# A change to a kernel

A Trainium2 kernel in raw Bass. Each change is traced through the code before it is run; then its result is given, and at the end why.

## The inputs

From the reference program:

~~~python
D_MODEL = 1024
BATCH = 1
SEQ = 1024
DEPTH = 1
DEC_BATCH = 8
DEC_SEQ = 1
PAST_LEN = 512
PAGE_SIZE = 128
BR_WIDTH = 512
N_BRANCH = 4
DN_HEADS = 4
DN_DK = 128
DN_DV = 128
DN_QKV = 2 * DN_HEADS * DN_DK + DN_HEADS * DN_DV
DN_CHUNK = 64
CONV_W = 4
LRU_WIDTH = 512
LRU_BLOCKS = 8
LRU_BW = LRU_WIDTH // LRU_BLOCKS
LRU_C = 8.0
FOX_HEADS = 4
FOX_HD = 128
Q_BLOCK = 128
FOX_F_BIAS = 3.0
MEM_TOKENS = 256
MEM_HEADS = 4
MEM_HD = 128
EPS = 1e-6
F32 = jnp.float32
IN_SIZES = (
    DN_QKV, DN_HEADS * DN_DV, DN_HEADS, DN_HEADS,
    LRU_WIDTH, LRU_WIDTH,
    FOX_HEADS * FOX_HD, FOX_HEADS * FOX_HD, FOX_HEADS * FOX_HD, FOX_HEADS, FOX_HEADS * FOX_HD,
    MEM_HEADS * MEM_HD, MEM_HEADS * MEM_HD,
    N_BRANCH * D_MODEL)
IN_OFFSETS = tuple(int(o) for o in np.cumsum(IN_SIZES)[:-1])
N_IN = int(sum(IN_SIZES))
FOX_F_OFF = int(sum(IN_SIZES[:9]))
kernel_name = 'hybrid_gdn_rglru_fox_mem_step'
~~~

The reference program's inputs, by name, type and shape:

~~~text
x_prompt: float32 [1, 1024, 1024]
x_sample: float32 [8, 1, 1024]
cache_fox_k: float32 [1, 40, 128, 4, 128]
cache_fox_v: float32 [1, 40, 128, 4, 128]
cache_fox_logf: float32 [1, 40, 128, 4]
cache_mem_k: float32 [1, 8, 256, 4, 128]
cache_mem_v: float32 [1, 8, 256, 4, 128]
state_dn: float32 [1, 8, 4, 128, 128]
state_dn_conv: float32 [1, 8, 3, 1536]
state_lru_h: float32 [1, 8, 512]
state_lru_conv: float32 [1, 8, 3, 512]
page_table: int32 [8, 4]
mem_prompt: float32 [1, 256, 1024]
norm_w: float32 [1, 1024]
w_in: float32 [1, 1024, 10252]
b_in: float32 [1, 10252]
dn_conv_w: float32 [1, 4, 1536]
dn_A_log: float32 [1, 4]
dn_dt_bias: float32 [1, 4]
dn_onorm_w: float32 [1, 128]
lru_conv_w: float32 [1, 4, 512]
lru_conv_b: float32 [1, 512]
lru_w_r: float32 [1, 8, 64, 64]
lru_b_r: float32 [1, 512]
lru_w_i: float32 [1, 8, 64, 64]
lru_b_i: float32 [1, 512]
lru_lambda: float32 [1, 512]
fox_qn_w: float32 [1, 128]
fox_kn_w: float32 [1, 128]
mem_norm_w: float32 [1, 1024]
w_mem_kv: float32 [1, 1024, 1024]
mem_qn_w: float32 [1, 128]
mem_kn_w: float32 [1, 128]
w_branch: float32 [1, 4, 512, 1024]
w_out: float32 [1, 1024, 1024]
~~~

## The kernel

This version passes the check below. Parts that the changes do not touch are left out, as marked.

~~~python
from contextlib import ExitStack, contextmanager
import concourse.bass as bass
from concourse import mybir
F32 = mybir.dt.float32
F32R = mybir.dt.float32r
I32 = mybir.dt.int32
I8 = mybir.dt.int8
ALU = mybir.AluOpType
ACT = mybir.ActivationFunctionType
AX = mybir.AxisListType
P = 128
D = 1024
# ... lines 13 to 15 left out
TOK = SEQ + NB
# ... lines 17 to 88 left out
class Kernel:
# ... lines 90 to 152 left out
    def gate_buffer(self, name):
        at = self.nc.sbuf_base
        with self.nc.sbuf_tensor(name, [P, H, TOK], F32) as G:
            yield G, self.rounded(name + "_r", at)
# ... lines 157 to 160 left out
    def G(self, eng):
# ... lines 162 to 477 left out
        K.left, K.first_tiles = left, two_tiles
class SmallColumns:
# ... lines 480 to 484 left out
        self.K = K
# ... lines 486 to 529 left out
        K, VT, EX, rows_out = self.K, self.VT, self.EX, self.N["rows_out"]
# ... lines 531 to 548 left out
        act.activation(self.WH, self.W[:], ACT.Identity).then_inc(N["split"], 1)
        act.activation(self.FAC[:], self.FAC[:], ACT.Exp).then_inc(N["split"], 1)
    def act_logits(self, act):
        N, col = self.N, self.col
        act.wait_ge(N["done"], 1)
        act.wait_ge(N["split"], 5)
        act.activation(self.Z.rearrange("p (a b) -> p a b", a=3), self.K.ps[0:2 * self.M, 3:6, 0:G3], ACT.Identity,
                       scale=col[:, 3:4], bias=col[:, 4:5]).then_inc(N["z"], 1)
    def act_values(self, act):
        N, DNB = self.N, self.DNB
        act.wait_ge(N["t1"], 1)
        act.activation(self.U[:], self.T1[:], ACT.Exp).then_inc(N["u"], 1)
        act.wait_ge(N["val"], 1)
        act.activation(self.K.TK[:, :, 2], self.VT[:, 0:TT8, DNB:DNB + 4], ACT.Exp)
        act.activation(self.EX[:], self.VT[0:NB, TT8], ACT.Exp).then_inc(N["beta"], 1)
    def act_turned(self, act):
        N = self.N
        act.wait_ge(N["cum"], 1)
        act.activation(self.K.TK[:, :, 0:2], self.sums.rearrange("p t (x h) -> p t x h", x=2), ACT.Identity
                       ).then_inc(N["moved"], 1)
        act.wait_ge(N["rowT"], 1)
        act.activation(self.ROWS[:], self.rows, ACT.Identity).then_inc(N["out"], 1)
    def dve_split(self, dve):
        N, col = self.N, self.col
        v = self.K.V(dve)
        dve.wait_ge(N["prep"], 5)
        dve.wait_ge(N["split"], 2)
        dve.tensor_tensor(self.WL, self.W[:], self.WH.bitcast(F32), ALU.subtract).then_inc(N["split"], 1)
        dve.scalar_tensor_tensor(col[:, 4:5], col[:, 0:1], col[:, 3:4], col[:, 1:2], ALU.mult, ALU.add
                                 ).then_inc(N["split"], 1)
        dve.tensor_scalar(self.FAC[:], self.FAC[:], -1.0, None, ALU.mult).then_inc(N["split"], 1)
        dve.wait_ge(N["split"], 5)
    def dve_values(self, dve):
        N, T, T1, VT, PRE, FF = self.N, self.T, self.T1, self.VT, self.PRE, self.FF
        v = self.K.V(dve)
        flat = lambda x: x[:].rearrange("p t c -> p (t c)")
        dve.wait_ge(N["tr"], 1)
        v.step(dve.tensor_reduce(T[:, 0:TT8], self.turned[:, 0:TT8].rearrange("p t (x c) -> p t c x", x=2),
                                 AX.X, ALU.add))
        v.do(dve.tensor_reduce(T[0:NB, TT8], self.turned[0:NB, TT8].rearrange("p (x c) -> p c x", x=2),
                               AX.X, ALU.add))
        v.do(dve.tensor_scalar(flat(T1), flat(T), -1.0, None, ALU.mult))
        dve.tensor_tensor(flat(T1), flat(T1), flat(T), ALU.min).then_inc(N["t1"], 1)
        dve.wait_ge(N["u"], 1)
        log1p_exp(v, flat(T), flat(self.U), flat(self.S), flat(self.S2), flat(VT))
        dve.tensor_tensor(VT[:], VT[:], self.FAC[:].unsqueeze(1).broadcast_to([P, TT8 + 1, self.M]), ALU.mult
                          ).then_inc(N["val"], 1)
        for t in range(1, TT8):
            dve.wait_ge(N["val"], t)
            dve.tensor_tensor(PRE[:, t], PRE[:, t - 1], VT[:, t - 1, FF:FF + 4], ALU.add).then_inc(N["val"], 1)
    def pe_logits(self, pe):
        K, N = self.K, self.N
        pe.wait_ge(N["split"], 3)
        for k in range(KD):
            for n, x in enumerate((K.hH, K.hL)):
                for g in range(3):
                    last = pe.matmul(K.ps[0:2 * self.M, 3 + g, 0:G3], self.WHL[:, k], x[:, k, g * G3:(g + 1) * G3],
                                     start=(k == 0 and n == 0), stop=(k == KD - 1 and n == 1))
        last.then_inc(N["done"], 1)
    def pe_turn(self, pe):
        K, N, M = self.K, self.N, self.M
        pe.wait_ge(N["z"], 1)
        for t in range(TT8):
            pe.transpose(self.turned[:, t], self.Z[:, t * P:(t + 1) * P], K.ident[0:2 * M, 0:2 * M])
        pe.transpose(self.turned[0:NB, TT8], self.Z[:, SEQ:TOK], K.ident[0:2 * M, 0:2 * M]).then_inc(N["tr"], 1)
    def pe_sums(self, pe):
        N, VT, FF = self.N, self.VT, self.FF
        pe.wait_ge(N["val"], TT8)
        pe.matmul(self.sums, self.TRI[:], VT[:, 0:TT8, 0:2 * H], start=True, stop=False)
        pe.matmul(self.sums[:, :, FF:FF + H], self.ALL[:], self.PRE[:], start=False, stop=True).then_inc(N["cum"], 1)
    def pe_rows(self, pe):
        K, N = self.K, self.N
        pe.wait_ge(N["moved"], 1)
        pe.wait_ge(N["beta"], 1)
        pe.transpose(self.rows, K.TK[:].rearrange("p t x h -> p (t x h)"), K.ident[:]).then_inc(N["rowT"], 1)
    def pe_step(self, pe, j, k):
        if (j, k) == (4, 1):
            pe.wait_ge(*self.K.emptied(3))
# ... lines 627 to 635 stand in the diff
class SquareSums:
    def __init__(self, K, sb, tag, src, SUM, bank):
        self.K, self.src, self.SUM, self.bank = K, src, SUM, bank
        self.T = sb(tag + "_squares", [P, 2, H * P])
        self.turned, self.squared, self.summed = (K.sem(tag + x) for x in ("_sq_turned", "_squared", "_sq_summed"))
    def pe(self, pe, x):
        j, half = x // 2, x % 2
        if x:
            pe.wait_ge(self.squared, x)
        for y in range(H):
            t = H * half + y
            last = pe.transpose(self.K.ps[:, self.bank, y * P:(y + 1) * P], self.src(j)[:, t * P:(t + 1) * P],
                                self.K.ident[:])
        last.then_inc(self.turned, 1)
    def act(self, act, x):
        act.wait_ge(self.turned, x + 1)
        if x >= 2:
            act.wait_ge(self.summed, x - 1)
        act.activation(self.T[:, x % 2], self.K.ps[:, self.bank], ACT.Square).then_inc(self.squared, 1)
    def dve(self, dve, x):
        dve.wait_ge(self.squared, x + 1)
        dve.tensor_reduce(self.SUM[:, H * x:H * x + H], heads(self.T[:, x % 2]), AX.X, ALU.add
                          ).then_inc(self.summed, 1)
def conv_tiles(K, t0, n, name, states, par, silu, OUT, tag, tail, masks=None, squares=0, sums=None, small=False, side=None,
               first_tiles=None):
    nc = K.nc
    PAD = CONV - 1
    taps = PROW[name]
    end_lo = t0 + n + 2
    before, block = K.left, K.block
    K.stores(tag)
    XL, conv = tail.XL, tail.conv
    with ExitStack() as c:
        sb = lambda n_, s, d=F32: c.enter_context(nc.sbuf_tensor(tag + n_, s, d))
        XI = sb("_in", [P, 2, PAD + TOK])
        TH = sb("_th", [P, 2, TOK]) if silu else None
        norms = SquareSums(K, sb, tag, OUT, sums, 6) if squares else None
        padded, th, fin = (K.sem(tag + x) for x in ("_padded", "_tanh", "_silu"))
        def tap(j, t):
            return par[:, taps + j * n + t:taps + j * n + t + 1]
        small = SmallColumns(K, lambda n_, s, d=F32: c.enter_context(nc.sbuf_tensor(n_, s, d))) if small else None
        if True:
            @block.sync
            def _(sp):
                if small:
                    K.loads(sp, t0 + 3)
                    small.sync_loads(sp)
                    K.loads(sp, t0 + 9)
                    small.sync_stores(sp)
                if side:
                    side.conv_sync(sp)
                K.loads(sp, t0 + n + 2)
            @block.gpsimd
            def _(pool):
                before(pool)
                if small:
                    small.pool(pool)
                if side:
                    side.conv_pool(pool)
                pool.memset(XI[:, :, 0:PAD], 0.0).then_inc(padded, 1)
                if masks:
                    for x in range(15):
                        K.split_lo(pool, min(t0 + 3 + x, t0 + n))
                        masks.part(pool, x)
                K.split_lo(pool, end_lo)
            @block.scalar
            def _(act):
                if side:
                    side.conv_act(act)
                for j in range(n + 1):
                    if j < n:
                        t = t0 + j
                        K.split_hi(act, min(t + 2, end_lo))
                        if j == 0:
                            before(act)
                        if 3 <= j < squares + 3:
                            norms.act(act, 2 * (j - 3))
                            norms.act(act, 2 * (j - 3) + 1)
# ... lines 714 to 806 left out
        K.left = left
# ... lines 808 to 810 left out
        self.K, self.n, self.outs = K, n, (prompt_out, sample_out)
# ... lines 812 to 815 left out
        K = self.K
# ... lines 817 to 828 left out
        K = self.K
# ... lines 830 to 833 left out
class Side:
    def left(self, eng): pass
    def sync_first(self, sp): pass
    def sync_part(self, sp, j): pass
    def sync_last(self, sp): pass
    def sync_stores(self, sp): pass
    def pool_first(self, pool): pass
    def pool_part(self, pool, j): pass
    def act_first(self, act): pass
    def act_before(self, act, j): pass
    def act_after(self, act, j): pass
    def act_last(self, act): pass
    def dve_first(self, dve): pass
    def dve_part(self, dve, j): pass
    def dve_last(self, dve): pass
    def pe_part(self, pe, j, k): pass
    def pe_last(self, pe): pass
def gate_branch(K, t0, name, G, tag, side=None, spill=None, fetch=None, fresh=False,
                next_by_dve=False, then=None):
    nc = K.nc
    before, block = K.left, K.block
    slot = (lambda j: j % 2) if spill is not None else (lambda j: j)
    with ExitStack() as c:
# ... lines 857 to 860 left out
        if True:
            @block.sync
            def _(sp):
                def put(j):
                    sp.wait_ge(silu, j + 1)
                    sp.dma_start(spill[j], G[:, slot(j)]).then_inc(out[j % 2], 16)
# ... lines 867 to 894 left out
            def _(act):
                K.split_hi(act, t0 + 2)
                for j in range(4):
# ... lines 898 to 906 left out
                    act.activation(G[:, slot(j)].rearrange("p (a b) -> p a b", a=3), K.psum(t), ACT.Identity,
# ... lines 908 to 916 left out
                    act.activation(TH[:], G[:, slot(j)], ACT.Tanh).then_inc(th, 1)
# ... lines 918 to 922 left out
            def _(dve):
# ... lines 924 to 926 left out
                for j in range(4):
# ... lines 928 to 933 left out
                    g = G[:, slot(j)]
# ... lines 935 to 954 left out
        K.left = left
class BranchIn:
    FIRST, COUNT = 0, H
    def __init__(self, K, tag, gate, SRC, LO, loaded=None):
        self.G, self.H = gate
# ... lines 960 to 963 left out
    def dve_product(self, dve, j):
# ... lines 965 to 967 left out
        dve.tensor_tensor(src, self.piece(self.G, j), src, ALU.mult).then_inc(self.prod, 1)
# ... lines 969 to 983 left out
    def __init__(self, K, sb, t0, n, br, here, first=False, prepared=False, nxt=None, fetch=None,
                 late=None, begun=False, ahead=False):
        self.late, self.begun, self.ahead = late, begun, ahead
        self.K, self.t0, self.n, self.br, self.here = K, t0, n, br, here
        self.first, self.prepared, self.nxt, self.fetch = first, prepared, nxt, fetch
        self.before = K.left
# ... lines 990 to 1001 left out
        K = self.K
# ... lines 1003 to 1021 left out
        K, t0 = self.K, self.t0
# ... lines 1023 to 1042 left out
        K, NT, TH = self.K, self.NT, self.TH
# ... lines 1044 to 1073 left out
        K = self.K
# ... lines 1075 to 1114 left out
        K.left = left
def merge_and_output(K, t0, br, here):
# ... lines 1117 to 1119 left out
    K.y_out = [K.sem(f"y_out{q}") for q in range(NX)]
# ... lines 1121 to 1123 left out
    with ExitStack() as c:
# ... lines 1125 to 1130 left out
        RAW = [nc.alloc_sbuf_tensor_at("o_w_raw", [P, KD, HALF], F32, offset=at)[:], half(br.G[:])]
# ... lines 1132 to 1268 left out
        pool.wait_ge(self.made, self.n)
    def part(self, pool, x):
        if x == 14:
            for M, fill, op, other, pattern, mul in (
                    (self.NEGM, 0.0, ALU.is_ge, NEG, [[1, P]], -1),
                    (self.STR, -1.0, ALU.is_gt, 0.0, [[1, P]], -1),
                    (self.SEL, 1.0, ALU.is_ge, 0.0, [[0, P]], 1)):
                self.step(pool, pool.memset(M[:], fill))
                self.step(pool, pool.affine_select(out=M[:], in_=M[:], compare_op=op, fill=other,
                                                   base=1 - P if M is self.SEL else 0, pattern=pattern,
                                                   channel_multiplier=mul))
            return
        l, lower = x // 2, x % 2 == 0
        s = 1 << l
        M = self.LO if lower else self.UP
        self.step(pool, pool.memset(M[:, l], 0))
        v = M[:, l].rearrange("p (b r) -> p b r", r=2 * s)
        v = v[:, :, 0:s] if lower else v[:, :, s:2 * s]
        self.step(pool, pool.memset(v, 1))
        for base, mul in (((-s, 1), (2 * s - 1, -1)) if lower else ((0, 1), (s - 1, -1))):
            self.step(pool, pool.affine_select(out=v, in_=v, compare_op=ALU.is_ge, fill=0, base=base,
                                               pattern=[[-2 * s * mul, P // (2 * s)], [0, s]],
                                               channel_multiplier=mul))
class UnitFactors(Side):
    N_SUMS = 2 * H * TT8
    def __init__(self, K, kept, c, sums):
        nc = K.nc
        n = self.N_SUMS
        self.sums = sums
        self.K = K
        self.RN, self.GC = kept
        self.rows_in = K.sem("dn_rows_in")
        tmp = lambda n_, s: c.enter_context(nc.sbuf_tensor("u" + n_, s, F32))
        self.SS, self.TM, self.RB = tmp("_ss", [P, n]), tmp("_tm", [P, n]), tmp("_rows_in", [P, 2, H, TT8])
        self.ROWS = tmp("_rows", [n, P])
        self.DS, self.DR, self.DM = (tmp(x, [NB, 2, H]) for x in ("_d_ss", "_d_rn", "_d_tm"))
        self.N = {x: K.sem("unit_" + x) for x in ("read", "rn", "tr", "moved", "out", "d_tr", "d_sq", "d_rows")}
    def sync_part(self, sp, j):
        K, N = self.K, self.N
        if j == 0:
            sp.wait_ge(N["moved"], 1)
            sp.dma_start(K.d_unit.rearrange("x (t p) -> (x t) p", p=P), self.ROWS[:]).then_inc(N["out"], 16)
        if j == 1:
            sp.wait_ge(N["d_rows"], 2)
            sp.dma_start(K.d_qk.rearrange("r b h d -> b r h d"), self.R[:]).then_inc(N["out"], 16)
    def load_rows(self, sp, ch):
        K, cols = self.K, slice(ch * CH, (ch + 1) * CH)
        for q, src in enumerate((K.d_rows[ch, 0], K.d_unit[0:H, cols], K.d_unit[H:2 * H, cols])):
            sp.dma_start(self.GC[:, q], src.unsqueeze(0).broadcast_to([P, H, CH])
                         ).then_inc(self.rows_in, 16)
    def sync_last(self, sp):
        sp.wait_ge(self.N["out"], 32)
        self.load_rows(sp, 0)
    def dve_first(self, dve):
        K, N = self.K, self.N
        v = K.V(dve)
        flat = lambda x: x[:].rearrange("p r h t -> p (r h t)")
        half = self.N_SUMS // 2
        dve.tensor_scalar(self.SS[:], self.sums[:], EPS, None, ALU.add).then_inc(N["read"], 1)
        dve.wait_ge(N["read"], 1)
        rsqrt(v, self.SS[:], flat(self.RN), self.TM[:])
        v.do(dve.tensor_scalar(self.RN[:, 0], self.RN[:, 0], SCALE, None, ALU.mult))
        v.step(dve.tensor_copy(K.vdec[:], K.merged[:, H:2 * H, SEQ:TOK]))
        v.step(dve.tensor_copy(self.RB[:, 0], self.RN[:, 0]))
        dve.tensor_tensor(self.RB[:, 1], self.RN[:, 1], K.TK[:, :, 2].rearrange("p t h -> p h t"), ALU.mult
                          ).then_inc(N["rn"], 1)
    def dve_part(self, dve, j):
        if j != 1:
            return
        K, N, R, DS, DR, DM = self.K, self.N, self.R, self.DS, self.DR, self.DM
        v = K.V(dve)
        flat = lambda x: x[:].rearrange("b r h -> b (r h)")
        dve.wait_ge(N["d_sq"], 2)
        v.do(dve.tensor_reduce(DS[:], R[:], AX.X, ALU.add))
        v.do(dve.tensor_scalar(DS[:], DS[:], EPS, None, ALU.add))
        rsqrt(v, flat(DS), flat(DR), flat(DM))
        v.do(dve.tensor_scalar(DR[:, 0], DR[:, 0], SCALE, None, ALU.mult))
        for r in range(2):
            dve.tensor_tensor(R[:, r], heads(K.ps[0:NB, 7 - r]), DR[:, r].unsqueeze(2).broadcast_to([NB, H, P]),
# ... lines 1348 to 1358 stand in the diff
                    last = pe.transpose(K.ps[0:NB, 7 - r, h * P:(h + 1) * P], x[:, h, SEQ:TOK], K.ident[:])
                last.then_inc(N["d_tr"], 1)
    def act_before(self, act, j):
        K, N = self.K, self.N
        if j == 1:
            act.wait_ge(N["tr"], 1)
            act.activation(self.ROWS[:], K.ps[0:self.N_SUMS, 7, 0:P], ACT.Identity).then_inc(N["moved"], 1)
            for r in range(2):
                act.wait_ge(N["d_tr"], r + 1)
                act.activation(self.R[:, r], heads(K.ps[0:NB, 7 - r]), ACT.Square).then_inc(N["d_sq"], 1)
class DeltaOut:
    def __init__(self, K, sb):
        self.GATE, self.KN = sb("d_gate", [P, 2, TOK]), sb("d_kn", [P, H, P])
        self.spilled = [K.sem(f"dn_gate_out{q}") for q in range(2)]
        self.n = [0, 0]
    def sync_end(self, sp):
        for q in range(2):
            sp.wait_ge(self.spilled[q], 16 * self.n[q])
        sp.wait_ge(self.state_stored, 16)
class UnitsAndMemory(UnitFactors):
    def __init__(self, K, kept, c, tail, t_kv, sums):
        super().__init__(K, kept, c, sums)
        self.tail = tail
        tmp = lambda n_, s: c.enter_context(K.nc.sbuf_tensor("y" + n_, s, F32))
        self.GZ = tmp("_z_slots", [P, 2, TOK])
        self.X = tmp("_x", [P, 2, D])
        self.MH, self.ML = (c.enter_context(K.nc.sbuf_tensor(x, [P, KD, MEM], F32R)) for x in ("memH", "memL"))
        self.KV = tmp("_kv", [P, 2 * H, MEM])
        self.SQ = self.KV[:, 0:H].rearrange("p h m -> p (h m)")
        self.R = self.KV[0:NB, H:2 * H].rearrange("b h m -> b (h m)").rearrange("b (r h d) -> b r h d", r=2, h=H)
        self.M = [tmp(x, [P, 2]) for x in ("_ss", "_rs", "_tm")]
        self.Y = {x: K.sem("mem_" + x) for x in ("in", "sq", "scaled", "tr", "hi", "lo")}
        for x, q in ((2, 2), (3, 3), (6, 2), (7, 3)):
            K.raw_of[t_kv + x] = (q, self.X[:, q - 2].rearrange("p (k c) -> p k c", k=KD))
            if x < 4:
                K.raw_free[t_kv + x] = (self.Y["tr"], KD)
        self.w = lambda k: K.par[:, PROW["mem_norm_w"] + k:PROW["mem_norm_w"] + k + 1]
    def sync_first(self, sp):
        for t in range(2):
            sp.dma_start(self.X[:, t], self.K.i["mem_prompt"][0, t * P:(t + 1) * P]).then_inc(self.Y["in"], 16)
    def act_before(self, act, j):
        super().act_before(act, j)
        Y = self.Y
        if j == 0:
            act.wait_ge(Y["in"], 32)
            for t in range(2):
                act.activation(self.SQ, self.X[:, t], ACT.Square, accum_out=self.M[0][:, t:t + 1]
                               ).then_inc(Y["sq"], 1)
                act.wait_ge(Y["sq"], t + 1)
        if j == 2:
            for k in range(KD):
                act.wait_ge(Y["tr"], k + 1)
                act.activation(self.MH[:, k], self.K.ps[:, 6 + k % 2, 0:MEM], ACT.Identity, scale=self.w(k)
                               ).then_inc(Y["hi"], 1)
        if j == 3:
            self.tail.act(act, 2)
    def sync_stores(self, sp):
        self.tail.sync(sp)
    def left(self, eng):
        eng.wait_ge(self.N["out"], 32)
        eng.wait_ge(self.Y["lo"], KD)
        eng.wait_ge(self.tail.stored, 32)
    def dve_part(self, dve, j):
        super().dve_part(dve, j)
        K, Y = self.K, self.Y
        SS, RS, TM = self.M
        v = K.V(dve)
        if j == 0:
            dve.wait_ge(Y["sq"], 2)
            v.do(dve.tensor_scalar(SS[:], SS[:], 1.0 / D, EPS, ALU.mult, ALU.add))
            rsqrt(v, SS[:], RS[:], TM[:])
            for t in range(2):
                dve.tensor_scalar(self.X[:, t], self.X[:, t], RS[:, t:t + 1], None, ALU.mult
                                  ).then_inc(Y["scaled"], 1)
        if j == 2:
            for k in range(KD):
                dve.wait_ge(Y["hi"], k + 1)
                dve.scalar_tensor_tensor(self.ML[:, k], K.ps[:, 6 + k % 2, 0:MEM], self.w(k),
                                         self.MH[:, k].bitcast(F32), ALU.mult, ALU.subtract).then_inc(Y["lo"], 1)
# ... lines 1438 to 1453 left out
def delta_rule(K, masks, units, out, t0, t_kv):
# ... lines 1455 to 1458 left out
    with ExitStack() as c:
# ... lines 1460 to 1485 left out
        class FirstChunk(Side):
            def late_pe(self, pe, j, k): pass
# ... lines 1488 to 1492 left out
            def late_dve(self, dve): pass
# ... lines 1494 to 1498 left out
        before = K.left
        K.stores("dn")
        state_stored = K.stored
        if True:
# ... lines 1503 to 1527 left out
            def _(pool):
                g = K.G(pool)
# ... lines 1530 to 1725 left out
            def _(pe):
                def bulk(t, k):
# ... lines 1728 to 1813 left out
                for k in range(8):
                    bulk(t0, k)
# ... lines 1816 to 1827 left out
                for ch in range(NCH):
                    for s in range(SLOTS):
# ... lines 1830 to 1848 left out
                        bulk(tile_of(ch, s), s % 8)
                for k in range(8):
                    bulk(END - 1, k)
# ... lines 1852 to 1863 left out
        K.left = left
        out.state_stored = state_stored
class DeltaDecode(Side):
# ... lines 1867 to 1869 left out
        self.K = K
# ... lines 1871 to 1900 left out
    def pool_part(self, pool, j):
        K, N, SD, ADD, UU = self.K, self.N, self.SD, self.ADD, self.UU
        wide = lambda ap: ap.unsqueeze(2).broadcast_to([P, H, P])
        for b in self.POOL_AT[j]:
# ... lines 1905 to 1907 left out
            g = K.G(pool)
# ... lines 1909 to 1915 left out
        K, N, SK, UU, T, SD = self.K, self.N, self.SK, self.UU, self.T, self.SD
# ... lines 1917 to 1939 left out
        K, N = self.K, self.N
# ... lines 1941 to 1948 left out
        K, N = self.K, self.N
# ... lines 1950 to 1958 left out
        K, N = self.K, self.N
# ... lines 1960 to 1969 left out
        self.K, self.tail = K, tail
# ... lines 1971 to 1982 left out
        K = self.K
# ... lines 1984 to 1996 left out
        K = self.K
# ... lines 1998 to 2001 left out
        K, N = self.K, self.N
# ... lines 2003 to 2018 left out
        K, N = self.K, self.N
# ... lines 2020 to 2027 left out
        K, N = self.K, self.N
# ... lines 2029 to 2050 left out
        K, N = self.K, self.N
# ... lines 2052 to 2062 left out
        K, N, A, U = self.K, self.N, self.A, self.U
# ... lines 2064 to 2085 left out
    def __init__(self, K, tag, at=None):
        self.K, self.tag, self.at = K, tag, at or {}
# ... lines 2088 to 2099 left out
        K = self.K
# ... lines 2101 to 2112 left out
        K = self.K
# ... lines 2114 to 2120 left out
def project_tiles(K, t0, n, row, DST, tag, x=None, cols=TOK, turns=None, rows=None, stores=(), RQ=None,
                  preload=True, side=None, late=None, ready=None, first=None, settle=None,
                  fresh=None, early=(), by_dve=False, turned_first=False,
                  begun=False, ahead=False):
# ... lines 2125 to 2128 left out
    before, block = K.left, K.block
# ... lines 2130 to 2222 left out
                    def meanwhile(k, j=j, todo=todo, begin=begin):
                        if j == 0 and k == 0:
                            if ready:
                                pe.wait_ge(*ready)
                        if 0 <= k - begin < len(todo):
                            turns.pe(pe, todo[k - begin])
                        if late:
                            late.late_pe(pe, j, k)
                        if RQ is not None and j >= 1 and k in (4, 6):
                            if k == 4:
                                pe.wait_ge(*K.emptied(t0 + j - 1))
                            norms.pe(pe, 2 * (j - 1) + (k - 4) // 2)
                    K.project(pe, t0 + j, xH, xL, groups=3 if row is not None else 1,
                              cols=G3 if row is not None else cols, meanwhile=meanwhile)
            @block.vector
            def _(dve):
                v = K.V(dve)
                if by_dve:
                    dve.wait_ge(K.w_lo, K.at_lo)
                    K.split_lo(dve, end)
                if side or rows is not None or RQ is not None:
                    before(dve)
                if side:
                    for j in range(n):
                        if j == n - 1:
                            K.low_part(dve, side.lent)
                        side.dve_part(dve, j)
                if rows is not None:
                    v.step(dve.memset(SS[:], 1.0))
                    v.do(dve.memset(T[:], 1.0))
                    for j, m in enumerate(sizes):
                        dve.wait_ge(turns.moved, after[j])
                        v.do(dve.tensor_tensor(T[0:m], row_list[j], row_list[j], ALU.mult))
                        v.do(dve.tensor_reduce(SS[0:m, j], T[0:m], AX.X, ALU.add))
                    v.do(dve.tensor_scalar(SS[:], SS[:], 1.0 / P, EPS, ALU.mult, ALU.add))
                    rsqrt(v, flat(SS), flat(RN), flat(TM))
                    for j, m in enumerate(sizes):
                        v.do(dve.tensor_tensor(row_list[j], row_list[j],
                                               RN[0:m, j].unsqueeze(2).broadcast_to([m, H, P]), ALU.mult))
                        dve.tensor_tensor(row_list[j], row_list[j], norm[0:m].unsqueeze(1).broadcast_to([m, H, P]),
                                          ALU.mult).then_inc(turns.normed, 1)
                if RQ is not None:
                    for x in range(2 * n):
                        norms.dve(dve, x)
                    dve.wait_ge(norms.summed, 2 * n)
                    v.do(dve.tensor_scalar(flat(QS), flat(QS), 1.0 / P, EPS, ALU.mult, ALU.add))
                    rsqrt(v, flat(QS), flat(RQ), flat(QM))
                    v.do(dve.tensor_scalar(flat(RQ), flat(RQ), SCALE, None, ALU.mult))
                if late:
                    late.late_dve(dve)
        stored, n_stored, v_n = K.stored, K.n_stored, K.v_n[0]
        def left(eng):
            if fresh is not None:
                before(eng)
            eng.wait_ge(*K.emptied(end - 1))
            if turns:
                eng.wait_ge(turns.moved, len(turns.turns))
            if rows is not None:
                eng.wait_ge(turns.normed, len(rows[0]))
            if RQ is not None:
                eng.wait_ge(K.v_sem, v_n)
            if stores or side:
                eng.wait_ge(stored, n_stored)
            if side:
                side.left(eng)
            if late:
                late.late_left(eng)
        K.left = left
        if RQ is not None:
            K.last_norms = lambda pe, x: norms.pe(pe, 2 * (n - 1) + x)
class GateBulk:
    def __init__(self, K, sb, tag, t0, n, slots):
        self.K, self.t0, self.n, self.slots = K, t0, n, slots
        self.GATE = sb("_gate", [P, slots, TOK])
        self.spilled = [K.sem(f"{tag}_gate_out{q}") for q in range(slots)]
    def act(self, act, t):
        K, j, q = self.K, t - self.t0, (t - self.t0) % self.slots
        act.wait_ge(K.tile_done, t + 1)
# ... lines 2301 to 2306 stand in the diff
        sp.wait_ge(*K.emptied(t))
        sp.dma_start(K.d_gate[K.gate_of[t]], self.GATE[:, q]).then_inc(self.spilled[q], 16)
    def left(self, eng):
        for q in range(self.slots):
            eng.wait_ge(self.spilled[q], 16 * len(range(q, self.n, self.slots)))
class SiluBulk:
    def __init__(self, K, sb, tag, t0, name, G):
        self.K, self.t0, self.name, self.G = K, t0, name, G
        self.TH = sb("_gth", [P, TOK])
        self.th, self.silu = K.sem(tag + "_gth"), K.sem(tag + "_silu")
    def act(self, act, t):
        K, G, j = self.K, self.G, t - self.t0
        act.wait_ge(K.tile_done, t + 1)
# ... lines 2320 to 2325 stand in the diff
        act.activation(self.TH[:], G[:, j], ACT.Tanh).then_inc(self.th, 1)
    def dve(self, dve, t):
        j = t - self.t0
        dve.wait_ge(self.th, j + 1)
        dve.scalar_tensor_tensor(self.G[:, j], self.TH[:], 1.0, self.G[:, j], ALU.add, ALU.mult).then_inc(self.silu, 1)
    def sync(self, sp, t): pass
    def left(self, eng):
        eng.wait_ge(self.silu, 4)
def attend(K, KT, V, RQ, Q, tag, fox, t0, nt, new_bulk, turned, branch=None):
    nc, i = K.nc, K.i
# ... lines 2336 to 2342 stand in the diff
    halves = [(n, a, min(512, nb[n] * P - a)) for n in range(len(its)) for a in range(0, nb[n] * P, 512)]
    half_of = [[x for x in range(len(halves)) if halves[x][0] == n] for n in range(len(its))]
    W = SEQ if fox else MEM
    NP = PAGES if fox else MEM // P
    PW = NP * P
    R = NB * H
    END = t0 + nt
    PARTS = 2 * len(its)
    steps = [(t0 + j, k) for j in range(nt) for k in range(KD)]
    lead, steps = steps[:LEAD], steps[LEAD:]
    steps_at = [steps[x * len(steps) // PARTS:(x + 1) * len(steps) // PARTS] for x in range(PARTS)]
    begun_at = [[t for t, k in steps_at[2 * n] + steps_at[2 * n + 1] if k == 0] for n in range(len(its))]
    ended_at = [[t for t, k in x if k == KD - 1] for x in steps_at]
    if fox:
        KEYS, LOGF, MAX, EXP, TURN, LAST = (3, 4, 5, 6, 7, 11, 12, 13), 14, 15, 16, 17, 31
        VALUES = (19, 20, 21, 22, 23, 27, 28, 29)
    else:
        KEYS, LOGF, MAX, EXP, TURN, LAST = (4, 6, 8, 10, 12, 14, 16, 18), 19, 19, 20, 21, 31
        VALUES = (22, 23, 24, 25, 26, 27, 28, 29)
    ready_at = {TT8 * (j + 1) + 4: j for j in range(H - 1)} if branch else {}
    keys_at = {n: b for b, n in enumerate(KEYS)}
    values_at = {n: b for b, n in enumerate(VALUES)}
    with ExitStack() as c:
        sb = lambda n_, s, d=F32: c.enter_context(nc.sbuf_tensor(tag + n_, s, d))
        bulk = new_bulk(sb)
        LG = sb("_logits", [P, NL, W])
        PT = sb("_pT", [P, 2, UB, P])
        OQ = sb("_o_rows", [P, 2, P])
        NM, RS = sb("_negmax", [P, 4]), sb("_sum", [P, 4])
        if fox:
            C, PG, c_in, pg_in, drained = fox
        N = {x: K.sem(tag + "_" + x) for x in ("rel", "s", "lg", "max", "exp", "rs", "pT",
                                               "pTe", "v", "od", "b", "oe")}
        KV = sb("_kv", [P, 2, NP, H, P])
        QB = sb("_qb", [P, H * P])
        QS, QN, QM = sb("_qs", [NB, H]), sb("_qn", [NB, H]), sb("_qm", [NB, H])
        SB = sb("_scores", [P, NP, NB, H])
        DLG = sb("_d_logits", [P, H * P])
        ROWS2 = [QB, DLG]
        SUMS = [heads(x[:]) for x in ROWS2]
        QR = DLG[0:NB, 0:H * P].rearrange("p (h d) -> p h d", h=H)
        DL = DLG[0:R, 0:PW]
        PC = sb("_p_cols", [P, NP, R])
        DM, DS = sb("_dm", [R, 1]), sb("_ds", [R, 1])
        OA = sb("_oa", [P, R])
        M = {x: K.sem(tag + "_d_" + x) for x in
             ("q", "qsq", "qr", "q_out", "qb0", "qb1", "k_in0", "k_in1", "used", "sc", "scT", "max", "exp", "p", "pT", "vs",
              "pTe", "v_in0", "v_in1", "o", "oa", "lf_in", "lfT", "lfs", "row_in", "newT", "newv")}
        if fox:
            LF = sb("_lf", [P, NP, NB, H])
            CC = QB[0:R]
            LN, SN = sb("_lf_new", [R, 1]), sb("_s_new", [R, 4])
            Q3, K3, V3 = (sb(x, [R, P]) for x in ("_q3", "_k3", "_v3"))
        w_bc = K.qnw if fox else K.mqnw
        cache = ("cache_fox_k", "cache_fox_v") if fox else ("cache_mem_k", "cache_mem_v")
        per_load = 16 * (NP if fox else 1)
        BANK = K.ps[:, 7]
        TB = 5
        VO, BO = K.ps[:, 6, 0:P], K.ps[:, 6, P:2 * P]
        decode_out = lambda: Q(slice(None), slice(SEQ, TOK)).rearrange("p h b -> p b h")
        before, block, last_norms = K.left, K.block, K.last_norms
        if True:
            @block.sync
            def _(sp):
                def load_c(h):
                    sp.wait_ge(N["rel"], TT8 * h)
                    sp.dma_start(C[:].rearrange("p (t d) -> p t d", d=P),
                                 K.d_rows[:, 1, h].unsqueeze(0).broadcast_to([P, TT8, P])).then_inc(c_in, 16)
                def load(which, b):
                    src = i[cache[which]]
                    s = M[("k_in" if which == 0 else "v_in") + str(b % 2)]
                    pages = [sp.value_load(PG[0:1, b * NP + g:b * NP + g + 1], min_val=0, max_val=src.shape[1] - 1)
                             for g in range(NP)] if fox else None
                    if which == 0 and b >= 2:
                        sp.wait_ge(M["sc"], b - 1)
                    if which == 1:
                        if b < 2:
                            sp.wait_ge(M["sc"], NB - 1 + b)
                        else:
# ... lines 2422 to 2454 left out
                for n in range(len(its)):
# ... lines 2456 to 2466 left out
                    for t in ended_at[2 * n] + ended_at[2 * n + 1]:
                        bulk.sync(sp, t)
                K.loads(sp, END + 2)
            @block.gpsimd
            def _(pool):
                g = K.G(pool)
# ... lines 2473 to 2602 left out
            def _(dve):
# ... lines 2604 to 2698 left out
                for n in range(len(its)):
# ... lines 2700 to 2705 left out
                        decode_keys(keys_at[n])
                    if n == LOGF and fox:
                        decode_sum_logf()
                    if n == MAX:
                        decode_max()
                    if n == EXP:
                        decode_normalise()
                    if n in values_at:
                        decode_values(values_at[n])
                    for t in ended_at[2 * n] + ended_at[2 * n + 1]:
                        bulk.dve(dve, t)
                    if n in ready_at:
                        dve.wait_ge(N["oe"], TT8 * (ready_at[n] + 1))
                        dve.wait_ge(bulk.silu, ready_at[n] + 1)
                        branch.dve_product(dve, ready_at[n])
                    if n - 2 in ready_at:
                        branch.dve_lo(dve, ready_at[n - 2])
                    if n == LAST and fox:
                        decode_add_new()
            @block.scalar
            def _(act):
                a = K.A(act)
                def exps(n):
                    w = nb[n] * P
                    act.wait_ge(N["max"], n + 1)
                    act.activation(LG[:, n % NL, 0:w], LG[:, n % NL, 0:w], ACT.Exp, bias=NM[:, n % 4:n % 4 + 1],
                                   accum_out=RS[:, n % 4:n % 4 + 1]).then_inc(N["exp"], 1)
                def turned(u):
                    k = units[u][2]
                    act.wait_ge(N["pT"], u + 1)
                    if u >= 2:
                        act.wait_ge(N["v"], u - 1)
                    act.activation(PT[:, u % 2, 0:k], heads(K.ps[:, TB])[:, 0:k], ACT.Identity
                                   ).then_inc(N["pTe"], 1)
                def divide(n):
                    act.wait_ge(N["v"], of_tile[n][-1] + 1)
                    act.wait_ge(N["rs"], n + 1)
                    if n >= 1:
                        act.wait_ge(N["b"], min(n, len(its) - 1))
                    act.activation(OQ[:, n % 2], VO, ACT.Identity,
                                   scale=RS[:, n % 4:n % 4 + 1]).then_inc(N["od"], 1)
                def out(n):
                    h, t = its[n]
                    act.wait_ge(N["b"], n + 1)
                    act.activation(Q(h, slice(t * P, (t + 1) * P)), BO, ACT.Identity
                                   ).then_inc(N["oe"], 1)
                def decode(n):
                    if n == EXP:
                        act.wait_ge(M["max"], 1)
                        last = act.activation(DL, DL, ACT.Exp, bias=DM[:], accum_out=DS[:])
                        if fox:
                            a.step(last)
                            last = act.activation(SN[:, 1:2], SN[:, 0:1], ACT.Exp, bias=DM[:])
                        last.then_inc(M["exp"], 1)
                    if n == TURN:
                        act.wait_ge(M["pT"], 1)
                        act.activation(PC[:].rearrange("p g r -> p (g r)"), BANK[:, 0:NP * R], ACT.Identity
                                       ).then_inc(M["pTe"], 1)
                    if n == LAST:
                        act.wait_ge(M["o"], NB)
                        act.activation(OA[:].rearrange("p (b h) -> p b h", b=NB) if fox else decode_out(),
                                       BANK[:, 0:R].rearrange("p (b h) -> p b h", b=NB), ACT.Identity
                                       ).then_inc(M["oa"], 1)
                K.split_hi(act, t0 + 2)
                before(act)
                act.wait_ge(M["q"], 1)
                act.activation(QR, heads(BANK[0:NB]), ACT.Square).then_inc(M["qsq"], 1)
                exps(0)
                for n in range(len(its)):
                    if n + 1 < len(its):
                        exps(n + 1)
                    for t in ended_at[2 * n]:
                        bulk.act(act, t)
                    for u in of_tile[n]:
                        turned(u)
                        if n >= 1 and u == of_tile[n][0]:
                            divide(n - 1)
                            if n >= 2:
                                out(n - 2)
# ... lines 2785 to 2790 stand in the diff
                    for t in begun_at[n]:
                        K.split_hi(act, t + 2)
                K.split_hi(act, END + 1)
                divide(len(its) - 1)
                out(len(its) - 2)
                out(len(its) - 1)
        v_n = K.v_n[0]
        def left(eng):
            eng.wait_ge(N["oe"], len(its))
            eng.wait_ge(K.v_sem, v_n)
            eng.wait_ge(M["oa"], 1)
            bulk.left(eng)
        K.left = left
def build(nc, ins, outs):
    with ExitStack() as ctx:
        K = Kernel(nc, ins, outs, ctx)
        dram = lambda name, shape: nc.dram_tensor(name, shape, F32).ap()
        K.d_rows = dram("rows_g_c_beta", (TT8, 3, H, P))
        K.d_ab = dram("decode_alpha_beta_rows", (2, H, NB))
        K.d_lf = dram("decode_logf", (NB, H))
        K.d_qk = dram("decode_qk", (2, NB, H, P))
        K.d_unit = dram("unit_factors_q_k", (2 * H, SEQ))
        K.d_q = dram("decode_q", (NB, H, P))
        K.d_mkv = dram("mem_kv_spill", (2 * H, P, MEM))
        K.d_z = dram("z_gate_spill", (H, P, TOK))
        K.d_gate = dram("gate_spill", (4, KD, P, TOK))
        at = {}
        here = [[], [0, 1], [0], [0]]
        apart = [(n, d) for d in range(KD) for n in range(4) if d not in here[n]]
        with_delta, with_fox = apart[0:18], apart[18:28]
        K.gate_of = {}
        def plan(name, n, base=None):
            at[name] = len(K.tiles)
            K.plan_in(name, n, base=base)
        def plan_gate(n, d, base=None, kind="act"):
            K.gate_of[len(K.tiles)] = (n, d)
            a = OFF["gate"] + n * D + d * P
            K.plan(ins["w_in"][0, :, a:a + P].rearrange("(k p) c -> p k c", p=P), KD, kind, base)
        def plan_merge(n):
            at[f"merge{n}"] = len(K.tiles)
            wb = ins["w_branch"][0, n]
            for d in here[n]:
                plan_gate(n, d)
            for d in range(KD):
                K.plan(wb[:, d * P:(d + 1) * P].rearrange("(k p) c -> p k c", p=P), 4, "dve")
        plan("dn_qkv", 12)
        plan("dn_z", 4)
        at["mem_kv"] = len(K.tiles)
        for e in range(8):
            K.plan(ins["w_mem_kv"][0, :, e * P:(e + 1) * P].rearrange("(k p) c -> p k c", p=P), KD, "act")
        at["delta"] = len(K.tiles)
        for n, d in with_delta:
            plan_gate(n, d, 0, "gate")
        plan("fk", 4)
        plan("fv", 4)
        plan("fq", 4)
        at["with_fox"] = len(K.tiles)
        for n, d in with_fox:
            plan_gate(n, d, 0, "gate")
        plan("fg", 4)
        plan_merge(2)
        plan_merge(0)
        plan("lru_x", 4)
        plan("lru_g", 4)
        plan_merge(1)
        plan("mq", 4)
        plan("mg", 4, 0)
        plan_merge(3)
        sizes = [P] * TT8 + [NB]
        cols = lambda j: slice(j * P, j * P + sizes[j])
        rows_of = lambda p, s: [outs[p][0, 0, t * P:(t + 1) * P] for t in range(TT8)] + [outs[s][0, :, 0]]
        in_stack = lambda c: (lambda n_, s, d=F32: c.enter_context(nc.sbuf_tensor(n_, s, d)))
        KX = K.merged[:, H:2 * H]
        fox, kept, values, ends, memory = (ExitStack() for _ in range(5))
        with K.joined():
            setup(K)
            with ExitStack() as c:
                sb = in_stack(c)
                masks = DeltaMasks(K, sb)
# ... lines 2870 to 2891 left out
            with nc.sbuf_tensor("fox_k_new_rows", [NB, H, P], F32) as KS:
# ... lines 2893 to 2906 left out
        with K.joined():
# ... lines 2908 to 2923 left out
            with K.gate_buffer("z_gate") as GA:
                z_in = K.sem("z_in")
                in_a = BranchIn(K, "m0", GA, K.OT, K.OT_r, loaded=z_in)
                with K.gate_buffer("c_gate") as G:
                    in_c = BranchIn(K, "m2", G, K.merged, None)
                    gate_branch(K, at["fg"], "fg", G[0], "gc", fetch=(GA[0], K.d_z, z_in), then=in_c)
                    with nc.sbuf_tensor("c_low", [P, H, TOK], F32R) as LO:
# ... lines 2931 to 2933 left out
            G = ends.enter_context(K.gate_buffer("b_m_gate"))
            h_kept = [ends.enter_context(nc.sbuf_tensor(n_, s, F32))
                      for n_, s in (("lru_h_cols", [P, H, 9]), ("lru_h_rows", [9, BW]))]
            with ExitStack() as c:
# ... lines 2938 to 2942 left out
                gate_branch(K, at["lru_g"], "lru_g", G[0], "gb", lru, fresh=True)
            KV = memory.enter_context(nc.sbuf_tensor("mem_kv_in", [P, 2 * H, MEM], F32))
            merge_branch(K, at["merge1"], 1, BranchIn(K, "m1", G, K.OT, K.OT_r), here[1],
                         fetch=(KV, K.d_mkv, K.sem("mem_kv_in")), late=lru, ahead=True)
            K.project_alone(at["mq"])
        with K.joined():
# ... lines 2949 to 2964 left out
            in_m = BranchByHead(K, "m3", G, K.OT, K.OT_r)
            attend(K, KX, VR, RQ, lambda h, t: K.OT[:, h, t], "ma", False, at["mg"], 4,
                   lambda sb: SiluBulk(K, sb, "ma", at["mg"], "mg", G[0]), (turns.moved, len(turns.turns)), branch=in_m)
# ... lines 2968 to 2997 left out
~~~

## The check

Each version is built for the chip and then run in the instruction-level simulator with its race detector on. The run must end, and the outputs must be finite and agree with the reference within bounds. A version can fail by a data race, a semaphore race, a deadlock, NaN or inf, wrong values, a read of memory that it has not written, or a refusal by the build. The simulator fills memory that was never written with NaN and refuses most reads of bytes that still belong to an earlier tile.

## Change 1, to the kernel above

~~~diff
--- before.py
+++ after.py
@@ -627,9 +627,9 @@
             self.pe_logits(pe)
         if (j, k) == (5, 1):
             self.pe_turn(pe)
-        if (j, k) == (6, 1):
+        if (j, k) == (6, 3):
             self.pe_sums(pe)
-        if (j, k) == (6, 5):
+        if (j, k) == (6, 7):
             self.pe_rows(pe)
         if (j, k) == (8, 0):
             pe.wait_ge(self.N["out"], 1)
@@ -1348,11 +1348,11 @@
                               ALU.mult).then_inc(N["d_rows"], 1)
     def pe_part(self, pe, j, k):
         K, N = self.K, self.N
-        if (j, k) == (1, 0):
+        if (j, k) == (1, 1):
             pe.wait_ge(N["rn"], 1)
             pe.transpose(K.ps[0:self.N_SUMS, 7, 0:P], self.RB[:].rearrange("p r h t -> p (r h t)"), K.ident[:]
                          ).then_inc(N["tr"], 1)
-        if (j, k) == (1, 3):
+        if (j, k) == (1, 4):
             pe.wait_ge(N["moved"], 1)
             for r, x in enumerate((K.OT, K.merged)):
                 for h in range(H):
@@ -2301,6 +2301,7 @@
         if j >= self.slots:
             act.wait_ge(self.spilled[q], 16 * (j // self.slots))
         K.evac_by_bank(act, t, self.GATE[:, q])
+    def act_tanh(self, act, t): pass
     def dve(self, dve, t): pass
     def sync(self, sp, t):
         K, q = self.K, (t - self.t0) % self.slots
@@ -2320,6 +2321,8 @@
         b = BROW[self.name] + j
         act.activation(G[:, j].rearrange("p (a b) -> p a b", a=3), K.psum(t), ACT.Identity, scale=0.5,
                        bias=K.hbias[:, b:b + 1]).then_inc(K.evac_act, 1)
+    def act_tanh(self, act, t):
+        K, G, j = self.K, self.G, t - self.t0
         act.wait_ge(*K.emptied(t))
         if j >= 1:
             act.wait_ge(self.silu, j)
@@ -2336,7 +2339,7 @@
     its = [(h, t) for h in range(H) for t in range(TT8)]
     nb = [t + 1 if fox else MEM // P for _, t in its]
     NL = 3
-    LEAD = 6
+    LEAD = 8
     UB = 4 if fox else MEM // P
     units = [(n, b, min(UB, nb[n] - b)) for n in range(len(its)) for b in range(0, nb[n], UB)]
     of_tile = [[u for u, x in enumerate(units) if x[0] == n] for n in range(len(its))]
@@ -2785,6 +2788,8 @@
                         if u == of_tile[n][0]:
                             for t in ended_at[2 * n + 1]:
                                 bulk.act(act, t)
+                    for t in ended_at[2 * n] + ended_at[2 * n + 1]:
+                        bulk.act_tanh(act, t)
                     decode(n)
                     if n - 1 in ready_at:
                         branch.act_hi(act, ready_at[n - 1])
~~~

### Trace

1. The diff, hunk by hunk.
 - `pe_step`: `pe_sums` moves from (6,1) to (6,3), and `pe_rows` from (6,5) to (6,7). Semaphores: val, cum, moved, beta, rowT. PSUM views: `sums`, `rows`.
 - `UnitFactors.pe_part`: the row transpose moves from (1,0) to (1,1) and the decode transposes from (1,3) to (1,4). Banks 7 and 6; semaphores rn, tr, moved, d_tr.
 - `GateBulk`: gains an empty `act_tanh`.
 - `SiluBulk`: `act` is cut after the evacuation. `act_tanh` holds the `emptied(t)` wait, the `silu` wait and the Tanh (TH, th).
 - `attend`: `LEAD` goes from 6 to 8, which changes `lead`, `steps`, `steps_at`, `begun_at` and `ended_at`.
 - `attend`, Activation loop: `act_tanh` for both halves' ended tiles, after the units of tile n.

2. `pe_sums` and `pe_rows`. `pe_sums` waits `N["val"] >= TT8` and increments cum. Activation's `act_turned` waits cum and increments moved, and `pe_rows` waits moved 1 and beta 1. The order sums, move, rows is the same at k = 3 and 7 as at 1 and 5. Does (6,7) still come before the reader of rowT? `pe.wait_ge(self.N["out"], 1)` sits at (8,0), and `out` is raised by Activation after rowT, so PE issues the transpose before it waits for the result. The place of `act_turned` among Activation's tile steps is left out, so whether an Activation wait meets PE in a cycle there cannot be settled from the printed lines.

3. `UnitFactors.pe_part`. At (1,1) PE waits rn 1, and `dve_first` raises it with no PE dependence at j = 1. Activation's `act_before(1)` waits tr 1, copies bank 7 to ROWS and raises moved. At (1,4) PE waits moved 1 and only then overwrites bank 7 for r = 0, then bank 6. Activation waits `d_tr >= r + 1` before each Square. Bank 7 is therefore ordered by tr, moved, d_tr. If Activation evacuates an earlier tile before `act_before(1)`, that needs only earlier PE work. Nothing reverses here.

4. Split of `SiluBulk.act`. Which names does the new method use? `K, G, j` are bound by its first line, `self.TH`, `self.th` and `self.silu` in `__init__`. `b` is used only in the first half, which still computes it. Tanh reads G[:, j] after `K.emptied(t)`, which follows the evacuation's `evac_act` increment, so that read is ordered. `GateBulk` gets its own empty method, so the call exists for both classes.

5. Does delaying Tanh cause a cycle? SiluBulk is used with fox False, where nb is 2 for every tile and UB is 2, so `of_tile[n]` holds one unit. Odd-part tiles already had their Tanh after `turned`, `divide(n - 1)` and `out(n - 2)`. For even-part tiles it now moves there too. DVE waits th in `bulk.dve` at iteration n. Whether anything Activation needs before that point comes later on DVE depends on lines 2700-2705, which are left out. The odd-part case had the same shape, so this adds no new kind of wait.

6. `LEAD = 8`, run by hand. KD is 8: D_MODEL / 128, with `[P, 2, D]` viewed as `"p (k c) -> p k c", k=KD`. `steps` lists (t0,0)..(t0,7),(t0+1,0).. and so on.
 - With 6: lead = (t0,0)..(t0,5), and the rest starts (t0,6),(t0,7). For nt = 4 that leaves 26 steps in 64 parts. (t0,7) is index 1 and falls in part 4, since 4*26//64 = 1 and 5*26//64 = 2. So `ended_at[4] = [t0]`.
 - With 8: lead = (t0,0)..(t0,7), the whole first tile. The rest is 24 steps starting at (t0+1,0). `ended_at` takes `t for t, k in x if k == KD - 1` over `steps_at` only, so t0 is in no entry of `ended_at`. The first entry is t0+1: index 7, part 21 (21*24//64 = 7, 22*24//64 = 8), n = 10.

7. Who else evacuates t0? On Activation the printed code runs `K.split_hi(act, t0 + 2)`, `before(act)`, the wait M["q"], the Square, `exps(0)`, then the loop. `bulk.act` is called only for members of `ended_at[2 * n]` and `ended_at[2 * n + 1]`. After the loop come only `split_hi`, `divide` and `out`. So `bulk.act(act, t0)` is never issued. `bulk.dve` is likewise driven by `ended_at`, and `bulk.sync` too in the printed loop.

8. Consequence in the memory call. At n = 10 Activation's program has `bulk.act(t0+1)` and then `act_tanh(t0+1)` with j = 1. It waits `K.emptied(t0+1)` and then `act.wait_ge(self.silu, 1)`. `silu` is incremented only by `dve(t)`. DVE's first call is also for t0+1 and first waits `self.th >= 2`, while `th` is incremented only by the Tanh that Activation has not issued. Were these waits reached, Activation would wait for DVE and DVE for Activation: a closed cycle. `left` also waits silu 4, when only three calls remain.

9. Consequence in the fox call, which comes earlier. nt is 10, so 80 - 8 = 72 steps are left, and t0 is again absent. These gate tiles are planned with base 0, which points to one set of banks for all of them, so t0+1 needs t0's banks emptied. The body of `K.project`'s wait and of `emptied` is left out. If `emptied` is a cumulative count, PE's wait for t0's evacuation or `sp.wait_ge(*K.emptied(t))` falls short by the missing increments and stops here already. `GateBulk.left` also waits `16 * len(range(q, self.n, self.slots))`, which counts j = 0; its store is never issued by the printed loop, so that wait cannot be met.

10. Could another fault be met first? If PE did not wait on the missing evacuation, it would overwrite t0's unread banks. That gives no racing read, since nobody reads them. The gate spill of t0 would be unwritten in DRAM, but its reader comes after the unmet `left` wait.

11. Ranking. The moves in `pe_step` and `pe_part` keep their semaphore order as far as the lines show, and the Tanh split is sound by itself. The certain fault is that LEAD equals KD: the first bulk tile finishes in the lead and its evacuation, Tanh and product or store are dropped. Waits that count it can never be met, first in the fox attention and in any case in the memory one. The forecast is a hang.

Verdict before the run: it deadlocks (chance of passing: 3 in 100).

### Result

The version deadlocked.

~~~text
DeadlockException: Deadlock detected!
simulate(): machine quiescent with 42 timeline(s) still parked — deadlock:
  core 0 I-10162: parked on SemWait { wait: SyncWait { sync_type: semaphore, id: 109, ant_name: Some("evac_gate"), wait_mode: sem_ge_imm, wait_value: Some(37), wait_reg: None }, receive_overhead_ns: 29 }
  core 0 I-101
~~~

## Trying a fix

Steps 6, 7 and 9 found it. The cut message parks I-10162 on `evac_gate` at 37, likely t0's missing evacuation in fox attention. `LEAD = 8` equals KD. A lead of 7 stays longer than 6 and returns (t0,7) to `steps_at`, feeding every `ended_at` loop.

~~~diff
--- before.py
+++ after.py
@@ -2340,5 +2340,5 @@
     nb = [t + 1 if fox else MEM // P for _, t in its]
     NL = 3
-    LEAD = 8
+    LEAD = 7
     UB = 4 if fox else MEM // P
     units = [(n, b, min(UB, nb[n] - b)) for n in range(len(its)) for b in range(0, nb[n], UB)]
~~~

With 7, fox has 73 steps and t0 ends in part 0, n = 0; memory has 25 and t0 ends in part 2, n = 1. All ten and all four tiles are served. In fox each next tile begins in a later part than the previous end, so the order resembles the old one. The memory silu counts precede `ready_at` 12, 20 and 28. Unprinted PE order and the untested `act_tanh` delay remain the risks. Chance of passing: 88 in 100.

The patched version passed the check.

The pass, in the simulator and not on a chip, confirms that the lead length was the fault. The patch cures it by returning (t0,7) to `steps`. It gives up one of the two added lead steps. `ended_at` could instead have been mended to count tiles that end in `lead`. That the parked wait belongs to t0 in the fox call stays a guess at left-out lines. The forecast's part-by-part order recounts correctly. No run tested the Tanh split or the moved PE work alone.

## Why change 1 failed

The deciding rule is the code's own counting: `ended_at` lists a tile only if its k = KD - 1 step is left in `steps_at`, so `LEAD` must stay below KD. Before the change `LEAD = 6` kept it there.

A chip would likely hang too: t0's evacuation is issued nowhere, and a later tile's evacuation, which could raise the same count, first waits in `bulk.act` for `K.tile_done` of its own tile. Not run there.

The trace in hindsight. The forecast was right. Steps 6 and 7 decided it, and their numbers hold on a recount: 26 and 24 remaining steps, parts 4 and 21, n = 10. So does the 72 of step 9. That step left open whether the stop comes already in the fox call; the wait on `evac_gate`, likely the kind planned for the gate tiles, points that way. The cycle of step 8 in the memory call was then likely not reached, and the patched version lacks it, since t0 is evacuated and gets its Tanh there. Steps 2, 5 and 9 rested partly on left-out lines. The pass of the patched version settles, for the simulator only and with all of them together, that the moved `pe_sums`, `pe_rows` and transposes and the Tanh split are accepted.

To carry over. When a lead or prologue length over flattened (tile, k) steps changes, check whether it reaches a tile's last step, and whether the list that triggers evacuation is built from the remainder only.
